# A change to a kernel

A Trainium2 kernel in raw Bass. Each change is traced through the code before it is run; then its result is given, and at the end why.

## The inputs

From the reference program:

~~~python
D_MODEL = 1024
BATCH = 1
SEQ = 512
DEPTH = 1
POOL_WIDTH = D_MODEL // 2
POOL_WINDOWS = (2, 4, 8, 16)
N_POOL_GROUPS = len(POOL_WINDOWS)
POOL_GROUP = POOL_WIDTH // N_POOL_GROUPS
N_HEADS = 8
HEAD_DIM = 64
ATTN_WIDTH = N_HEADS * HEAD_DIM
MOBA_BLOCK = 256
MOBA_TOPK = 3
Q_CHUNK = 32
D_FF = 4 * D_MODEL
N_BRANCHES = 2
IN_WIDTH = POOL_WIDTH + 3 * ATTN_WIDTH + N_BRANCHES * D_MODEL
EPS = 1e-6
NEG = -1e30
CHUNK = 64
D_CONV = D_MODEL
CONV_WIDTH = 31
SSM_EXPAND = 2
D_INNER = SSM_EXPAND * D_MODEL
N_SSM_HEADS = D_INNER // HEAD_DIM
D_STATE = 128
N_GROUPS = 4
SSM_CONV_WIDTH = 4
D_XBC = D_INNER + 2 * N_GROUPS * D_STATE
D_FF_2 = ((8 * D_MODEL // 3 + 255) // 256) * 256
IN_COLS = 2 * D_CONV + D_INNER + D_XBC + N_SSM_HEADS + 2 * D_MODEL
NORM_EPS = 1e-6
LN_EPS = 1e-5
_drawn_inputs = setup_inputs
def setup_inputs(seed=0):
    out = dict(first_inputs(seed))
    for name, value in second_inputs(seed + 1).items():
        if name != "x":
            out[name + "_2"] = value
    return out
def setup_inputs(seed=0):
    import zlib
    import numpy as np
    out = dict(_drawn_inputs(seed))
    spreads = {}
    factors = {'norm_mix_pre': 2.92,
     'b_gate': 8.0,
     'pool_scale': 3.743,
     'norm_mix_post': 3.606,
     'norm_mlp_pre': 4.129,
     'norm_mlp_post': 12.375,
     'b_ada_mix_2': 8.0,
     'norm_mix_w_2': 3.515,
     'conv_dw_b_2': 42.42,
     'conv_ln_w_2': 24.13,
     'conv_ln_b_2': 200.0,
     'ssm_conv_b_2': 59.146,
     'd_skip_2': 200.0,
     'ssm_norm_w_2': 18.254,
     'b_ada_ffn_2': 24.077,
     'norm_ffn_w_2': 8.0}
    for name, (base, spread) in spreads.items():
        noise = np.random.default_rng([zlib.crc32(name.encode()), seed]).standard_normal(out[name].shape)
        drawn = base * np.exp(spread * noise) if base else spread * noise
        out[name] = __import__('jax').numpy.asarray(drawn.astype(out[name].dtype))
    for name, factor in factors.items():
        out[name] = (out[name] * factor).astype(out[name].dtype)
    return out
~~~

## The kernel

This version passes the check below. Parts that the changes do not touch are left out, as marked.

~~~python
from contextlib import ExitStack
import numpy as np
import concourse.bass as bass
from concourse import mybir
F32 = mybir.dt.float32
F32R = mybir.dt.float32r
ACT = mybir.ActivationFunctionType
ALU = mybir.AluOpType
AX = mybir.AxisListType
P = 128
S = 512
D = 1024
# ... lines 13 to 16 left out
QT = S // P
PANEL = 16 * P
# ... lines 19 to 21 left out
GH = 8
# ... lines 23 to 25 left out
FFN_GROUPS = 2
FC = 11
# ... lines 28 to 33 left out
PAIRS = 4
P_PAIR = 0
# ... lines 36 to 46 left out
P_FFN = P_WOUT2 + 4
P_END = P_FFN + FFN_GROUPS * (FC + 8)
# ... lines 49 to 77 left out
def build(nc, x_in, w_in, cols_in, poolw_in, ada_in, c_in, out):
# ... lines 79 to 84 left out
    with ExitStack() as ctx:
        def sb(name, shape, dt=F32):
            return ctx.enter_context(nc.sbuf_tensor(name, shape, dt))
        def sem(name):
            return ctx.enter_context(nc.semaphore(name))
        gemm_bank = [ctx.enter_context(nc.psum_tensor(f"gemm_bank{b}", [P, S], F32)) for b in range(4)]
        aux = [ctx.enter_context(nc.psum_tensor(f"aux_bank{b}", [P, S], F32)) for b in range(4)]
        raw = [sb(f"w_raw{s}", [P, PANEL]) for s in range(2)]
# ... lines 93 to 100 left out
        scratch = sb("scratch", [P, 16, S])
        b_hi = nc.alloc_sbuf_tensor_at("b_hi", [P, KC, S], F32R, offset=b_at)
        b_lo = nc.alloc_sbuf_tensor_at("b_lo", [P, KC, S], F32R, offset=b_at + KC * CHUNK)
        b_raw = scratch[:, KC:2 * KC, :]
        arena_at = nc.sbuf_base
        arena = sb("arena", [P, 32, S])
        f_hi = nc.alloc_sbuf_tensor_at("f_hi", [P, FC, S], F32R, offset=arena_at)
        f_lo = nc.alloc_sbuf_tensor_at("f_lo", [P, FC, S], F32R, offset=arena_at + FC * CHUNK)
        ada_w = [arena[:, 8 + 3 * s:11 + 3 * s, :].rearrange("p a n -> p (a n)") for s in range(ADA_SLOTS)]
        c_row = arena[:, 30:32, :].rearrange("p a n -> p (a n)")
        conv_u = arena[:, 0:8, :]
        y_ssm = arena[:, 8:24, :]
        g_conv = arena[:, 24:32, :]
        g_ssm = arena[:, 0:8, :]
        ssm_out = arena[:, 16:24, :]
        ffn_t = [arena[:, 22 + s, :] for s in range(2)]
        ffn_raw = [arena[:, 24 + s, :] for s in range(2)]
        x_dt = scratch[:, 2:6, :]
        state = scratch[:, 6:9, :]
        cb = scratch[:, 9, :]
        b_t = scratch[:, 10, :]
        c_t = scratch[:, 11, :]
        b_n = sb("b_n", [P, S])[:, :]
        e_row = [scratch[:, 0, :], scratch[:, 1, :], b_t, b_n]
        ln_sq = scratch[:, 0:8, :]
        u_buf = scratch[:, 12:14, :]
# ... lines 127 to 143 stand in the diff
        x_win = [seg_pair[:, 0, :], seg_pair[:, 1, :], state[:, 2, :]]
        dt_x = scratch[0:SSM_HEADS, 4, :]
        dt_e, dt_s, dt_q = [scratch[:, 2, c * P:(c + 1) * P] for c in range(3)]
        dt_r, dt_p = [aux[3][:, c * P:(c + 1) * P] for c in range(1, 3)]
        da_t = scratch[:, 3, 0:P]
# ... lines 149 to 154 left out
        cum_g, dt_g, win_g, dec_g = [sb(n, [P, QT, GH]) for n in ("cum_g", "dt_g", "win_g", "dec_g")]
        gcol = sb("gcol", [P, GCOLS])
        shift_pair = nc.alloc_sbuf_tensor_at("shift_pair", [P, 2 * KC], F32R, offset=cum_at)
        shift_row = arena[0:2, 28, 0:2 * P]
# ... lines 159 to 171 left out
        group_root = sb("group_root", [P, GROUPS * QT])
        sq = sb("sq", [P, 2, S])
# ... lines 174 to 181 stand in the diff
        r_row = acc31[:, 1, :]
        cross = acc31[:, 1, :]
        cross_sum = row_b[:, 1, :]
        gained_sq = [tmp[:, 0, :], tmp[:, 1, :]]
# ... lines 186 to 190 left out
        step3 = [tmp[:, 0, :], tmp[:, 1, :], acc31[:, 0, :]]
        pool_step = {3: arena[:, 20, :], 5: arena[:, 21, :], 7: arena[:, 22, :]}
        new_sq = [arena[:, 23 + n, :] for n in range(7)] + [aux[3][:, :]]
        first_relu = arena[:, 21, :]
# ... lines 195 to 197 left out
        ident = sb("ident", [P, P])
        ones = sb("ones", [P, P])
# ... lines 200 to 208 left out
        w_loaded = [sem(f"w_loaded{s}") for s in range(2)]
        w_hi_ready = sem("w_hi_ready")
        w_lo_ready = sem("w_lo_ready")
        tile_done = sem("tile_done")
        bank_free = [sem(f"bank_free{b}") for b in range(4)]
# ... lines 214 to 217 left out
        w_part_ready = sem("w_part_ready")
        w_low_part = sem("w_low_part")
# ... lines 220 to 226 stand in the diff
        sq_read = sem("sq_read")
        added = [sem("added_dve"), sem("added_pool")]
# ... lines 229 to 238 left out
        s_read = sem("s_read")
        max_ready = sem("max_ready")
# ... lines 241 to 248 stand in the diff
        einsum_done = sem("einsum_done")
        gate_ready = sem("gate_ready")
# ... lines 251 to 264 left out
        mod_ready = sem("mod_ready")
# ... lines 266 to 272 stand in the diff
        cum_stored = sem("cum_stored")
# ... lines 274 to 332 left out
        ginv_ready = sem("ginv_ready")
# ... lines 334 to 340 stand in the diff
        f_hi_ready = sem("f_hi_ready")
# ... lines 342 to 344 left out
        def col(name, k):
            c = COLS[name] + k
            return cols[:, c:c + 1] if isinstance(c, int) else cols[:, bass.ds(c, 1)]
# ... lines 348 to 355 left out
        def chunk(t, k):
            if isinstance(k, int):
                return t[:, k, :]
            return t[:, bass.ds(k, 1), :].rearrange("p a n -> p (a n)")
# ... lines 360 to 363 left out
        def _(sp):
            sp.dma_start(cols[:, 0:KC], cols_in[:, 0:KC]).then_inc(gain_loaded, 16)
            for c in range(FIRST_PIECES):
                loaded = w_part_loaded[c] if c < FIRST_PIECES - 1 else w_loaded[0]
                sp.dma_start(raw[0][:, first_piece(c)], w_in[0][:, first_piece(c)]).then_inc(loaded, 16)
                for k in (2 * c, 2 * c + 1):
                    sp.dma_start(h[:, k, :], x_in[:, k, :]).then_inc(x_loaded[k], 16)
# ... lines 371 to 381 stand in the diff
            parts = [(0, k, k + 2) for k in (0, 2, 4, 6)] + [(1, 0, 2), (1, 2, 4), (1, 4, 6), (1, 6, 7), (1, 7, 8)]
            for n, first, end in parts:
                sp.wait_ge(out_raw, KC * n + end)
                sp.dma_start(out[:, first:end, HALF[n]], a_raw[:, first:end, HALF[n]]).then_inc(out_done, 16)
# ... lines 386 to 404 stand in the diff
                    pool.wait_ge(*(rounded or (w_hi_ready, 2 * i + s + 1)))
                for q in pieces:
                    w = slice(q * PANEL // LOW_PIECES, (q + 1) * PANEL // LOW_PIECES)
                    ins = pool.tensor_tensor(wlo[s][:, w], raw[s][:, w], whi[s][:, w].bitcast(F32), ALU.subtract)
                    if q == LOW_PIECES - 1:
                        ins.then_inc(w_lo_ready, 1)
            def panels_of(at, until):
                with pool.Fori(at, until) as i:
                    low_parts(i, 0)
                    low_parts(i, 1)
            pool.wait_ge(w_lo_ready, 2)
# ... lines 416 to 441 left out
            panels_of(P_CONV // 2 + 1, P_END // 2)
            if P_END % 2:
                low_parts(P_END // 2, 0)
        @block.tensor
        def _(pe):
            def high_products(bank, slot, blocks, hi, lo, ready=None, of=slice(None)):
                for n, (blk, k) in list(enumerate(blocks))[of]:
# ... lines 449 to 451 left out
                    pe.matmul(gemm_bank[bank][:, :], whi[slot][:, w], hi[:, k, :], start=(n == 0), stop=False)
                    pe.matmul(gemm_bank[bank][:, :], whi[slot][:, w], lo[:, k, :], start=False, stop=False)
            def low_products(bank, slot, blocks, hi):
                last = len(blocks) - 1
                for n, (blk, k) in enumerate(blocks):
                    mm = pe.matmul(gemm_bank[bank][:, :], wlo[slot][:, blk * P:blk * P + P], hi[:, k, :],
                                   start=False, stop=(n == last))
                mm.then_inc(tile_done, 1)
            def tile_high(i, panel, t, p_it, t_it, blocks, hi, lo, ready=None, first=False, of=slice(None)):
# ... lines 461 to 463 left out
                high_products(t % 4, panel % 2, blocks, hi, lo, ready, of)
            def tile_low(i, panel, t, p_it, blocks, hi, first=False):
                if first:
                    pe.wait_ge(w_lo_ready, panel + p_it * i + 1)
# ... lines 468 to 471 left out
            def tile_pair(tiles, hi, lo, hi_ready, lo_ready, low_weights_first):
                for n in range(len(tiles[0][5])):
                    pe.wait_ge(hi_ready[0], hi_ready[1] + n)
                    for i, panel, t, p_it, t_it, blocks in tiles:
# ... lines 476 to 481 left out
                        if low_weights_first:
                            if n == 0:
                                pe.wait_ge(w_lo_ready, panel + p_it * i + 1)
                            pe.matmul(gemm_bank[t % 4][:, :], wlo[panel % 2][:, w], hi[:, k, :], start=False, stop=False)
                if not low_weights_first:
                    for i, panel, t, p_it, t_it, blocks in tiles:
                        pe.wait_ge(w_lo_ready, panel + p_it * i + 1)
# ... lines 489 to 502 left out
            def spread(n):
                pe.wait_ge(rinv_ready, n + 1)
                for j in range(QT):
# ... lines 506 to 515 stand in the diff
                def block(k, t):
                    return slice((2 * k + t) * P, (2 * k + t + 1) * P)
# ... lines 518 to 532 left out
                def low_weights(n):
                    last = n == FIRST_PIECES - 1
                    if last:
                        pe.wait_ge(w_lo_ready, 1)
# ... lines 537 to 550 left out
            def first_sums():
                pe.wait_ge(added[0], 7)
                for j in range(QT):
                    mm = pe.matmul(aux[0][:, j:j + 1], sq_acc[:, j * P:(j + 1) * P], ones[:, 0:1],
                                   start=(j == 0), stop=(j == QT - 1), skip_group_check=True)
                mm.then_inc(sum_done, 1)
            def pair_of_heads(i, first):
                def g(j):
                    tile(i, j // 2, j, 4, 8, wide(j), a_hi, a_lo, first=j % 2 == 0)
                def third(j, part):
                    if part == 0:
                        tile_high(i, j // 2, j, 4, 8, wide(j), a_hi, a_lo, first=j % 2 == 0, of=slice(0, KC // 2))
                    elif part == 1:
                        high_products(j % 4, (j // 2) % 2, wide(j), a_hi, a_lo, of=slice(KC // 2, KC))
                    else:
                        tile_low(i, j // 2, j, 4, wide(j), a_hi, first=j % 2 == 0)
                def scores(qt):
                    if qt == 0:
                        pe.wait_ge(bank_free[0], 2 * i + 2)
                        pe.wait_ge(bank_free[1], 2 * i + 2)
                    else:
                        pe.wait_ge(s_read, 8 * i + 2 * qt)
                    n = P * (qt + 1)
                    for head in range(2):
# ... lines 575 to 603 stand in the diff
                    tile_high(0, 1, 2, 4, 8, wide(2), a_hi, a_lo, first=True)
                    first_sums()
                    tile_high(0, 1, 3, 4, 8, wide(3), a_hi, a_lo, of=slice(0, KC // 2))
                    spread(0)
                    tile_low(0, 1, 2, 4, wide(2), a_hi, first=True)
                    third(3, 1)
                    scores(0)
                    third(3, 2)
                    scores(1)
                    third(4, 0)
                    scores(2)
# ... lines 615 to 621 stand in the diff
                    g(2)
                    scores(0)
# ... lines 624 to 637 stand in the diff
                pair_of_heads(i, False)
            def branch_tiles(panel, t, k0):
# ... lines 640 to 656 left out
            with pe.Fori(0, 2) as i:
# ... lines 658 to 661 left out
            def keep_busy(bank, count):
                for _ in range(count):
                    pe.transpose(aux[bank][:, P:2 * P], ident[:, :], ident[:, :])
            def sums_of_sum(steps, squares_made=None):
# ... lines 666 to 670 left out
                for n, of in enumerate(parts):
                    for j in range(QT):
                        mm = pe.matmul(aux[0][:, j:j + 1], of[:, j * P:(j + 1) * P], ones[:, 0:1],
# ... lines 674 to 676 left out
            def keep_products(bank, count):
                for _ in range(count):
# ... lines 679 to 688 left out
            def first_four():
# ... lines 690 to 693 left out
                for n, k in enumerate(NEW_ORDER):
                    pe.wait_ge(a_hi_ready, 2 * KC + n + 1)
                    for j in range(4):
# ... lines 697 to 700 left out
                        if j < 2:
                            if n == 0:
                                pe.wait_ge(w_lo_ready, P_MLP + 1)
# ... lines 704 to 774 left out
            def first_three():
                three = [(P_DT, T_DT, 0), (P_GRP, T_GRP, 0), (P_GRP, T_GRP + 1, 1)]
                for k in range(KC):
                    pe.wait_ge(a_hi_ready, 3 * KC + k + 1)
                    for panel, t, j in three:
# ... lines 780 to 784 left out
                        if k == 0:
                            pe.wait_ge(w_lo_ready, panel + 1)
# ... lines 787 to 814 left out
            def ssm_group(i, first):
                def g(j):
                    tile(i, P_GRP + j // 2, T_GRP + j, 8, 16, [(2 * k + j % 2, k) for k in range(KC)], a_hi, a_lo,
                         first=j % 2 == 0)
                def third(n):
                    j, part = 12 + n // 3, n % 3
                    blocks = [(2 * k + j % 2, k) for k in range(KC)]
                    if part == 0:
                        tile_high(i, P_GRP + j // 2, T_GRP + j, 8, 16, blocks, a_hi, a_lo, first=j % 2 == 0,
                                  of=slice(0, KC // 2))
                    elif part == 1:
                        high_products((T_GRP + j) % 4, (P_GRP + j // 2) % 2, blocks, a_hi, a_lo, of=slice(KC // 2, KC))
                    else:
                        tile_low(i, P_GRP + j // 2, T_GRP + j, 8, blocks, a_hi, first=j % 2 == 0)
# ... lines 829 to 907 left out
            def gate_tile(j, thirds=(0, 1, 2)):
                blocks = [(2 * k + j % 2, k) for k in range(KC)]
                if 0 in thirds:
                    tile_high(0, P_GATE + j // 2, T_GATE + j, 0, 0, blocks, a_hi, a_lo, first=j % 2 == 0,
                              of=slice(0, KC // 2))
# ... lines 913 to 926 left out
            pe.matmul(aux[1][:, :], ones[:, :], u_sum, start=True, stop=True).then_inc(mean_spread, 1)
# ... lines 928 to 988 left out
            def first_ffn_pair():
                slot = P_FFN % 2
                for k in range(KC):
                    pe.wait_ge(a_hi_ready, A_USE_FFN + k + 1)
                    for t in (T_FFN, T_FFN + 1):
# ... lines 994 to 998 left out
                        if k == 0:
                            pe.wait_ge(w_lo_ready, P_FFN + 1)
# ... lines 1001 to 1083 left out
            pe.wait_ge(w_lo_ready, p_last + 1)
# ... lines 1085 to 1100 left out
        def _(act):
            def round_weights(i, panel, p_it, tile_t, t_it):
                act.wait_ge(w_loaded[panel % 2], 16 * (panel // 2 + 1) + 16 * (p_it // 2) * i)
                if tile_t:
                    act.wait_ge(tile_done, tile_t + t_it * i)
                act.activation(whi[panel % 2][:, :], raw[panel % 2][:, :], ACT.Copy).then_inc(w_hi_ready, 1)
# ... lines 1107 to 1115 left out
            def load_ada(piece, slot):
                act.dma_start(ada_w[slot], ada_in[bass.ds(piece, 1)].rearrange("a p n -> (a p) n")) \
                    .then_inc(ada_loaded[slot], 16)
# ... lines 1119 to 1123 left out
            for n in range(FIRST_PIECES):
                part = first_piece(n)
                act.wait_ge(w_part_loaded[n] if n < FIRST_PIECES - 1 else w_loaded[0], 16)
                act.activation(whi[0][:, part], raw[0][:, part], ACT.Copy) \
# ... lines 1128 to 1133 left out
            round_weights(0, 1, 0, 0, 0)
# ... lines 1135 to 1137 left out
            with act.Fori(0, PAIRS) as i:
                def exps(qt):
                    n = P * (qt + 1)
                    for head in range(2):
                        u = 2 * qt + head
# ... lines 1143 to 1163 stand in the diff
            act.dma_start(c_row, c_in.to_broadcast([P, D])).then_inc(c_loaded, 16)
            for b in range(4):
                act.wait_ge(bank_free[b], 1 + 2 * PAIRS)
            for m in range(KC):
                for k in (8 + m, m):
                    act.activation(gates[:, k, :], gates[:, k, :], ACT.Sigmoid, bias=col("b_gate", k)) \
                        .then_inc(gate_ready, 1)
                act.wait_ge(tile_done, T_BRANCH + m + 1)
                act.activation(y_attn[:, m, :], gemm_bank[m % 4][:, :], ACT.Copy).then_inc(bank_free[m % 4], 1)
                if m % 4 == 3:
                    round_weights(0, P_BRANCH + 2 + m // 4, 0, T_BRANCH + m + 1, 0)
# ... lines 1175 to 1178 left out
            for m in range(KC):
                act.wait_ge(m_ready, m + 1)
                act.activation(a_hi[:, m, :], a_raw[:, m, :], ACT.Copy).then_inc(a_hi_ready, 1)
                if m % 4 == 3:
                    round_weights(0, P_WOUT + m // 4, 0, T_BRANCH + 8 + m + 1, 0)
# ... lines 1184 to 1187 left out
            for i in range(2):
                for j in range(4):
# ... lines 1190 to 1194 left out
                    if 4 * i + j in (1, 3, 5):
                        round_weights(i, P_WOUT + 2 + j // 2, 2, T_WOUT + j + 1, 4)
            roots(1, sum_done, 2)
            round_weights(0, P_MLP + 1, 0, T_MLP, 0)
            act.wait_ge(r_second, 1)
            act.activation(r_row, aux[0][:, :], ACT.Copy).then_inc(r_copied, 1)
# ... lines 1201 to 1208 left out
            round_weights(0, P_MLP + 2, 0, T_MLP + 2, 0)
# ... lines 1210 to 1215 left out
            def mlp(i, first, last):
                for j in range(8):
# ... lines 1218 to 1227 left out
                    if first and j == 1:
                        round_weights(0, P_MLP + 3, 0, T_MLP + 4, 0)
                    elif j % 2 == 1 and not (first and j == 3):
                        round_weights(i, P_MLP + 2 + j // 2, 8, t + 1, 16)
                for j in range(8):
# ... lines 1233 to 1245 left out
                    if last and j == KC - 1:
                        act.wait_ge(w_loaded[P_GRP % 2], 16 * (P_GRP // 2 + 1))
                        act.wait_ge(tile_done, T_DT)
                        for of, ready in ((slice(0, PANEL // 2), first_half), (slice(PANEL // 2, PANEL), w_hi_ready)):
                            act.activation(whi[P_GRP % 2][:, of], raw[P_GRP % 2][:, of], ACT.Copy).then_inc(ready, 1)
                    elif j % 2 == 1:
                        round_weights(i, P_MLP + 6 + j // 2, 8, t + 1, 16)
            mlp(0, True, False)
            with act.Fori(1, MLP_GROUPS - 1) as i:
# ... lines 1255 to 1271 left out
            act.activation(dt_x, gemm_bank[T_DT % 4][0:SSM_HEADS, :], ACT.Identity,
                           bias=cols[0:SSM_HEADS, COLS["dt_bias"]:COLS["dt_bias"] + 1]).then_inc(bank_free[T_DT % 4], 1)
# ... lines 1274 to 1281 stand in the diff
                act.activation(dec_t[:, :], aux[2][:, P:2 * P], ACT.Exp).then_inc(win_ready2, 1)
                act.activation(win_t[:, :], win_t[:, :], ACT.Exp).then_inc(win_ready2, 1)
                act.wait_ge(cum_step, 1)
                act.dma_start(cum_dram, cum[:, :]).then_inc(cum_stored, 16)
            def ssm_group(i, first, last):
                def grp_round(j):
                    round_weights(i, P_GRP + j // 2 + 2, 8, T_GRP + j + 1, 16)
# ... lines 1289 to 1293 left out
                def load_rows(k):
                    at = GH * i + 2 * k
                    heads = cum_dram[at:at + 2, :] if isinstance(at, int) else cum_dram[bass.ds(at, 2), :]
# ... lines 1297 to 1305 left out
                for q in range(2):
                    src = bank_of(2 * q + 1)
                    act.activation(u_buf[:, q, :], src, ACT.Sigmoid).then_inc(freed(2 * q + 1), 1)
# ... lines 1309 to 1320 left out
                def c4_end(n):
                    j = 4 + n
                    act.wait_ge(freed(j), free_value(T_GRP + j) + 4 * i)
                    if n < 4:
# ... lines 1325 to 1329 left out
                        act.activation(chunk(y_ssm, 4 * i + n), e_row[n % 2], ACT.Copy).then_inc(xcopy, 1)
# ... lines 1331 to 1343 left out
                act.activation(chunk(g_conv, 2 * i), src, ACT.Copy).then_inc(freed(10), 1)
                act.wait_ge(bt_done, i + 1)
                act.activation(b_n, aux[2][:, :], ACT.Copy).then_inc(bn_ready, 1)
                src = bank_of(11)
                act.activation(chunk(g_conv, 2 * i + 1), src, ACT.Copy).then_inc(freed(11), 1)
# ... lines 1349 to 1370 left out
                def z_copy(q):
                    src = bank_of(12 + q)
                    act.activation(zbuf[q], src, ACT.Copy).then_inc(freed(12 + q), 1)
# ... lines 1374 to 1388 left out
                for q in range(2):
                    act.wait_ge(u_sum_step, 2 * i + q + 1)
                    act.activation(chunk(conv_u, 2 * i + q), aux[q][:, :], ACT.Copy).then_inc(uc_ready, 1)
# ... lines 1392 to 1404 left out
            def after(p, t):
                round_weights(0, p + 2, 0, t + 2, 0)
# ... lines 1407 to 1416 left out
            def store_gate(j):
                t = T_GATE + j
                act.wait_ge(tile_done, t + 1)
                act.activation(g_ssm[:, j, :], gemm_bank[t % 4][:, :], ACT.Copy).then_inc(bank_free[t % 4], 1)
# ... lines 1421 to 1449 left out
            for k in range(KC):
                act.activation(g_conv[:, k, :], g_conv[:, k, :], ACT.Sigmoid).then_inc(gc_ready, 1)
# ... lines 1452 to 1458 stand in the diff
                if m < 3:
# ... lines 1460 to 1464 left out
            for m in range(2):
                for j in range(2):
                    t = T_GATE2 + 2 * m + j
                    act.wait_ge(tile_done, t + 1)
                    act.activation(g_ssm[:, 4 + 2 * m + j, :], gemm_bank[t % 4][:, :], ACT.Sigmoid) \
                        .then_inc(bank_free[t % 4], 1)
                after(P_GATE2 + m, T_GATE2 + 2 * m)
                for k in range(4 * m, 4 * m + 4):
                    act.wait_ge(yop_raw, k + 1)
                    act.activation(b_hi[:, k, :], b_raw[:, k, :], ACT.Copy).then_inc(b_hi_ready, 1)
            for k in range(KC):
                act.wait_ge(yop_raw, KC + k + 1)
                act.activation(a_hi[:, k, :], a_raw[:, k, :], ACT.Copy).then_inc(a_hi_ready, 1)
            for m in range(4):
                for j in range(2):
                    t = T_SSM + 2 * m + j
                    act.wait_ge(tile_done, t + 1)
                    act.activation(ssm_out[:, 2 * m + j, :], gemm_bank[t % 4][:, :], ACT.Copy).then_inc(bank_free[t % 4], 1)
                after(P_SSM + m, T_SSM + 2 * m)
            for m in range(4):
                for k in range(2 * m, 2 * m + 2):
                    act.wait_ge(merged, k + 1)
                    act.activation(b_hi[:, k, :], b_raw[:, k, :], ACT.Copy).then_inc(b_hi_ready, 1)
                after(P_SSM + 4 + m, T_SSM + 8 + 2 * m)
            load_table(ACT.Sqrt)
            act.activation(shift_pair[:, :].rearrange("p (k n) -> p k n", n=2)[:, :, 0], mod[:, 24:24 + KC],
                           ACT.Copy).then_inc(shift_ready, 1)
# ... lines 1492 to 1500 left out
            for k in range(KC):
# ... lines 1502 to 1504 left out
                if k == 0:
                    act.wait_ge(shift_done, 1)
                    act.activation(shift_row, aux[2][0:2, 0:2 * P], ACT.Copy).then_inc(shift_read, 1)
            def ffn_up(grp, i, j, p_it, t_it, n_it):
# ... lines 1509 to 1523 left out
                act.activation(chunk(f_hi, kk), ffn_raw[(FC * grp + j) % 2], ACT.Copy).then_inc(f_hi_ready, 1)
# ... lines 1525 to 1551 left out
        def _(dve):
# ... lines 1553 to 1590 left out
            for n in range(FIRST_PIECES):
# ... lines 1592 to 1596 left out
                ins = dve.tensor_tensor(wlo[0][:, part], raw[0][:, part], whi[0][:, part].bitcast(F32), ALU.subtract)
                ins.then_inc(w_lo_ready if last else w_low_part, 1)
# ... lines 1599 to 1608 left out
            for n in range(FIRST_PIECES):
# ... lines 1610 to 1616 stand in the diff
            with dve.Fori(0, PAIRS) as i:
# ... lines 1618 to 1621 left out
                dve.scalar_tensor_tensor(q_s, gemm_bank[0][:, :], HEAD ** -0.5, r_row, ALU.mult, ALU.mult) \
                    .then_inc(bank_free[0], 1)
                store(1, k_s)
                store(2, v_s)
                for qt in range(QT + 1):
                    if qt < QT:
                        n = P * (qt + 1)
                        for head in range(2):
                            u = 2 * qt + head
                            dve.wait_ge(s_done, 8 * i + u + 1)
                            dve.scalar_tensor_tensor(probs[head][:, qt, 0:n], dist[:, S - n:S],
                                                     slopes[:, bass.ds(2 * i + head, 1)],
                                                     aux[head][:, 0:n], ALU.mult, ALU.add).then_inc(s_read, 1)
                        for head in range(2):
                            u = 2 * qt + head
                            dve.wait_ge(s_read, 8 * i + u + 1)
                            dve.tensor_reduce(neg_max[:, u:u + 1], probs[head][:, qt, 0:n], AX.X, ALU.max, negate=True) \
# ... lines 1639 to 1644 stand in the diff
                            u = 2 * qt - 2 + head
                            dve.wait_ge(exp_ready, 8 * i + u + 1)
                            dve.reciprocal(row_inv[:, u:u + 1], row_sum[:, u:u + 1]).then_inc(inv_step, 1)
                        for head in range(2):
                            u = 2 * qt - 2 + head
# ... lines 1650 to 1655 stand in the diff
                store(7, chunk(gates, 4 * i + 3))
                dve.wait_ge(b_hi_ready, i + 1)
# ... lines 1658 to 1660 left out
            dve.wait_ge(bank_free[3], 1 + 2 * PAIRS)
# ... lines 1662 to 1759 left out
            def add_mod(i):
                dve.wait_ge(ada_used, ADA_PIECES * i + ADA_PIECES)
                dve.tensor_tensor(mod[:, bass.ds(12 * i, 12)] if not isinstance(i, int) else mod[:, 12 * i:12 * i + 12],
                                  mod_part[:, :],
                                  cols[:, bass.ds(COLS["b_ada"] + 12 * i, 12)], ALU.add).then_inc(mod_ready, 1)
# ... lines 1765 to 1828 left out
            with dve.Fori(1, MLP_GROUPS - 1) as i:
# ... lines 1830 to 1867 left out
            def softplus_steps():
                n = 0
                def step(ins):
                    nonlocal n
# ... lines 1872 to 1878 stand in the diff
                step(dve.tensor_tensor(dt_q, dt_s, dt_s, ALU.mult))
# ... lines 1880 to 1895 left out
            def ssm_group(i, first, last):
# ... lines 1897 to 1902 left out
                def taps(count, chunks=(0, 1)):
                    for _ in range(count):
# ... lines 1905 to 1914 left out
                dve.tensor_copy(gcol[:, :], cols[:, bass.ds(COLS["group"] + GCOLS * i, GCOLS)]).then_inc(gcol_ready, 1)
                def head_columns():
                    for dst, src in ((cum_g, cum_t), (dt_g, dt_t), (win_g, win_t), (dec_g, dec_t)):
                        dve.tensor_copy(dst[:, :, :],
                                        src[:, :].rearrange("p (c h) -> p c h", c=QT)[:, :, bass.ds(GH * i, GH)]) \
# ... lines 1920 to 1962 left out
                def x_window(c):
# ... lines 1964 to 1967 left out
                    dve.tensor_tensor(dst.rearrange("p (h f) -> p h f", h=GH), a, b, ALU.mult).then_inc(xw_ready, 1)
# ... lines 1969 to 2095 left out
            for k in range(KC + 1):
                if k < KC:
# ... lines 2098 to 2104 left out
                    dve.tensor_tensor(ssm_out[:, k, :], ssm_out[:, k, :], g_ssm[:, k, :], ALU.mult).then_inc(ssm_step, 1)
# ... lines 2106 to 2235 left out
def weight_stream(v):
    def pick(w, chunks):
        return np.concatenate([w[:, c * P:(c + 1) * P] for c in chunks], axis=1)
    w_in, up, down = v["w_in"], v["w_up"], v["w_down"]
# ... lines 2240 to 2260 left out
    for g in range(FFN_GROUPS):
        chunks = range(FC * g, FC * g + FC)
        stream.append(panels(pick(ffn, [c + half for c in chunks for half in (0, FFN_GROUPS * FC)]), KC, 2))
        rows = np.zeros((16 * P, D), np.float32)
# ... lines 2265 to 2309 left out
~~~

## The check

Each version is built for the chip and then run in the instruction-level simulator with its race detector on. The run must end, and the outputs must be finite and agree with the reference within bounds. A version can fail by a data race, a semaphore race, a deadlock, NaN or inf, wrong values, a read of memory that it has not written, or a refusal by the build. The simulator fills memory that was never written with NaN and refuses most reads of bytes that still belong to an earlier tile.

## Change 1, to the kernel above

~~~diff
--- before.py
+++ after.py
@@ -127,17 +127,19 @@
         gates = arena[:, 0:16, :]
         y = arena[:, 0:8, :]
         pool_x = arena[:, 16:20, :]
-        probs = [arena[:, 20:24, :], scratch[:, 4:8, :]]
-        probs_t = [arena[:, 24:28, :], scratch[:, 12:16, :]]
+        probs = [arena[:, 21:25, :], scratch[:, 4:8, :]]
+        turned_p = [arena[:, 20:24, :], scratch[:, 3:7, :]]
+        probs_t = [arena[:, 25:29, :].rearrange("k t n -> k (t n)"), scratch[:, 12:16, :].rearrange("k t n -> k (t n)")]
+        probs_by = [of.rearrange("k (p t j e) -> k j t p e", p=QT, t=QT, j=QT) for of in probs_t]
         y_attn = arena[:, 20:28, :]
-        q_s = arena[:, 28, :]
-        k_s = arena[:, 29, :]
-        v_s = arena[:, 30, :]
-        v_n = arena[:, 31, :]
+        q_s = arena[:, 29, :]
+        k_s = arena[:, 30, :]
+        v_s = arena[:, 31, :]
         win = [arena[:, 28, :], arena[:, 29, :]]
         tmp = sb("tmp", [P, 2, S])
         acc31 = sb("acc31", [P, 2, S])
         sq_acc = acc31[:, 0, :]
+        turned_v, v_raw = tmp[:, 0, :], tmp[:, 1, :]
         first_sq = arena[:, 0:8, :]
         seg_pair = scratch[:, 14:16, :]
         ln_sum = b_n
@@ -174,8 +176,12 @@
         dist_at = nc.sbuf_base
         row_b = sb("row_b", [P, 2, S])
         dist = nc.alloc_sbuf_tensor_at("dist", [P, S], F32, offset=dist_at)
+        v_n = row_b[:, 1, :]
         row_pair = [acc31, row_b, seg_pair]
         seg = [row_pair[hh // 2 % 3][:, hh % 2, :] for hh in range(GH)]
+        v_dram = nc.dram_tensor("v_turned_rows", [P, QT, P], F32, kind="Internal").ap()
+        probs_dram = [nc.dram_tensor(f"probs_turned_rows{head}", [P, QT, QT, P], F32, kind="Internal").ap()
+                      for head in range(2)]
         cum_dram = nc.dram_tensor("cum_rows", [SSM_HEADS, S], F32, kind="Internal").ap()
         sq_sum = dist[:, :]
         y_sq = [sq[:, 0, :], sq[:, 1, :], tmp[:, 0, :], tmp[:, 1, :]]
@@ -220,7 +226,6 @@
         first_squares = sem("first_squares")
         poolw_loaded = sem("poolw_loaded")
         consts = sem("consts")
-        const_step = sem("const_step")
         dve_consts = sem("dve_consts")
         sq_ready = sem("sq_ready")
         sum_done = sem("sum_done")
@@ -241,8 +246,11 @@
         exp_ready = sem("exp_ready")
         inv_step = sem("inv_step")
         probs_ready = sem("probs_ready")
-        t_done = sem("t_done")
-        t_read = sem("t_read")
+        turned = sem("turned")
+        turned_stored = sem("turned_stored")
+        probs_moved = sem("probs_moved")
+        v_moved = sem("v_moved")
+        v_ready = sem("v_ready")
         pv_done = sem("pv_done")
         win_step = sem("win_step")
         win_ready = sem("win_ready")
@@ -266,7 +274,6 @@
         gain2_ready = sem("gain2_ready")
         decay_ready = sem("decay_ready")
         da_ready = sem("da_ready")
-        abs_ready = sem("abs_ready")
         exp_dt_ready = sem("exp_dt_ready")
         dt_step = sem("dt_step")
         cum_step = sem("cum_step")
@@ -334,7 +341,6 @@
         gspread_done = sem("gspread_done")
         yop_raw = sem("yop_raw")
         gc_ready = sem("gc_ready")
-        gs_ready = sem("gs_ready")
         ssm_step = sem("ssm_step")
         merged = sem("merged")
         f_raw = sem("f_raw")
@@ -371,11 +377,47 @@
             sp.dma_start(raw[1][:, :], w_in[1]).then_inc(w_loaded[1], 16)
             sp.dma_start(cols[:, KC:NCOL], cols_in[:, KC:NCOL]).then_inc(params_loaded, 16)
             sp.dma_start(poolw[:, :, :], poolw_in).then_inc(poolw_loaded, 16)
-            with sp.Fori(1, P_END // 2) as i:
-                for s in range(2):
-                    sp.wait_ge(w_lo_ready, 2 * i + s - 1)
-                    sp.dma_start(raw[s][:, :], w_in[bass.ds(2 * i + s, 1)].rearrange("a p n -> (a p) n")) \
-                        .then_inc(w_loaded[s], 16)
+            def load(m, slot):
+                sp.wait_ge(w_lo_ready, m - 1)
+                sp.dma_start(raw[slot][:, :], w_in[bass.ds(m, 1)].rearrange("a p n -> (a p) n")) \
+                    .then_inc(w_loaded[slot], 16)
+            def store_turned(i, qt, count):
+                sp.wait_ge(turned, 9 * i + count)
+                for head in range(2):
+                    sp.dma_start(probs_dram[head][:, :, qt, :], turned_p[head][:, qt, :].rearrange("k (g x) -> k g x", g=QT)) \
+                        .then_inc(turned_stored, 16)
+            def move_turned(first, end):
+                for head in range(2):
+                    to = probs_t[head].rearrange("k (p t x) -> k p t x", p=QT, t=QT)[:, :, first:end, :] \
+                        .rearrange("k p t x -> k p (t x)")
+                    rows = probs_dram[head].rearrange("(p k) g t x -> k p g t x", p=QT)[:, :, :, first:end, :] \
+                        .rearrange("k p g t x -> k p g (t x)")
+                    for g in range(QT):
+                        sp.dma_start(to[32 * g:32 * g + 32], rows[:, :, g, :]).then_inc(probs_moved, 16)
+            load(2, 0)
+            with sp.Fori(0, PAIRS) as i:
+                load(4 * i + 3, 1)
+                load(4 * i + 4, 0)
+                store_turned(i, 0, 2)
+                store_turned(i, 1, 4)
+                sp.wait_ge(turned, 9 * i + 5)
+                sp.dma_start(v_dram, turned_v.rearrange("k (g x) -> k g x", g=QT)).then_inc(turned_stored, 16)
+                store_turned(i, 2, 7)
+                sp.wait_ge(turned_stored, 16 * 9 * i + 16 * 7)
+                rows = v_dram.rearrange("(p k) g x -> k p g x", p=QT)
+                for g in range(QT):
+                    sp.dma_start(v_raw[32 * g:32 * g + 32, :].rearrange("k (p x) -> k p x", p=QT), rows[:, :, g, :]) \
+                        .then_inc(v_moved, 16)
+                move_turned(0, 3)
+                load(4 * i + 5, 1)
+                store_turned(i, 3, 9)
+                sp.wait_ge(turned_stored, 16 * 9 * i + 16 * 9)
+                move_turned(3, 4)
+                load(4 * i + 6, 0)
+            load(4 * PAIRS + 3, 1)
+            with sp.Fori(2 * PAIRS + 2, P_END // 2) as i:
+                load(2 * i, 0)
+                load(2 * i + 1, 1)
             if P_END % 2:
                 sp.wait_ge(w_lo_ready, P_END - 2)
                 sp.dma_start(raw[0][:, :], w_in[P_END - 1]).then_inc(w_loaded[0], 16)
@@ -386,19 +428,21 @@
             sp.wait_ge(out_done, 16 * len(parts))
         @block.gpsimd
         def _(pool):
-            pool.memset(ones[:, :], 1.0).then_inc(const_step, 1)
-            pool.wait_ge(const_step, 1)
+            pool.memset(ones[:, :], 1.0).then_inc(consts, 1)
+            pool.wait_ge(consts, 1)
             pool.affine_select(out=ident[:, :], in_=ones[:, :], compare_op=ALU.is_equal, fill=0.0, base=0,
                                pattern=[[-1, P]], channel_multiplier=1).then_inc(consts, 1)
             pool.iota(dist[:, :], [[-1, S]], base=S - P, channel_multiplier=1,
-                      allow_small_or_imprecise_dtypes=True).then_inc(const_step, 1)
-            pool.wait_ge(const_step, 2)
+                      allow_small_or_imprecise_dtypes=True).then_inc(consts, 1)
+            pool.wait_ge(consts, 3)
             pool.affine_select(out=dist[:, :], in_=dist[:, :], compare_op=ALU.is_ge, fill=MASKED, base=S - P,
                                pattern=[[-1, S]], channel_multiplier=1).then_inc(consts, 1)
             pool.iota(recip_count[:, :], [[1, 16]], base=1, channel_multiplier=0,
                       allow_small_or_imprecise_dtypes=True).then_inc(consts, 1)
             pool.affine_select(out=causal[:, :], in_=ones[:, :], compare_op=ALU.is_ge, fill=0.0, base=0,
                                pattern=[[1, P]], channel_multiplier=-1).then_inc(consts, 1)
+            for of in turned_p:
+                pool.memset(of[:, 0:3, :], 0.0).then_inc(consts, 1)
             def low_parts(i, s, pieces=range(LOW_PIECES), rounded=None):
                 if 0 in pieces:
                     pool.wait_ge(w_loaded[s], 16 * i + 16)
@@ -506,10 +550,10 @@
                     mm = pe.matmul(aux[1][:, j * P:(j + 1) * P], rinv[:, j:j + 1].to_broadcast([P, P]), ident[:, :],
                                    start=True, stop=True)
                 mm.then_inc(r_ready, 1)
-            pe.wait_ge(consts, 1)
+            pe.wait_ge(consts, 2)
             for _ in range(24):
                 pe.transpose(aux[3][:, 0:P], ident[:, :], ident[:, :])
-            pe.wait_ge(consts, 3)
+            pe.wait_ge(consts, 5)
             def first_pair():
                 def chunks(n):
                     return (2 * n, 2 * n + 1)
@@ -575,29 +619,15 @@
                         hp = slice(HEAD * head, HEAD * head + HEAD)
                         pe.matmul(aux[head][:, 0:n], q_s[hp, qt * P:(qt + 1) * P], k_s[hp, 0:n],
                                   start=True, stop=True).then_inc(s_done, 1)
-                def turn_v():
-                    pe.wait_ge(bank_free[2], 2 * i + 2)
-                    for t in range(QT):
-                        mm = pe.transpose(aux[2][:, t * P:(t + 1) * P], v_s[:, t * P:(t + 1) * P], ident[:, :])
-                    mm.then_inc(t_done, 1)
-                def turn_probs(n):
-                    head, j = n % 2, n // 2
-                    if n < 2:
-                        pe.wait_ge(probs_ready, 8 * i + 7 + head)
-                    if n >= 1:
-                        pe.wait_ge(t_read, 9 * i + n)
-                    bank = aux[0 if n % 2 == 0 else 2]
-                    for qt in range(j, QT):
-                        mm = pe.transpose(bank[:, qt * P:(qt + 1) * P], probs[head][:, qt, j * P:(j + 1) * P], ident[:, :])
-                    mm.then_inc(t_done, 1)
                 def values():
-                    pe.wait_ge(t_read, 9 * i + 9)
+                    pe.wait_ge(v_ready, i + 1)
+                    pe.wait_ge(probs_moved, 16 * 16 * i + 16 * 16)
                     pe.wait_ge(b_lo_ready, i + 1)
                     for j in range(QT):
                         for head in range(2):
                             hp = slice(HEAD * head, HEAD * head + HEAD)
                             mm = pe.matmul(aux[3][hp, j * P:S], v_n[:, j * P + HEAD * head:j * P + HEAD * head + HEAD],
-                                           probs_t[head][:, j, j * P:S], start=(j == 0), stop=(j == QT - 1))
+                                           probs_by[head][:, j, j:QT, :, :], start=(j == 0), stop=(j == QT - 1))
                     mm.then_inc(pv_done, 2)
                 if first:
                     first_pair()
@@ -615,7 +645,6 @@
                     third(4, 1)
                     scores(3)
                     third(4, 2)
-                    turn_v()
                 else:
                     tile_pair([(i, 0, j, 4, 8, wide(j)) for j in range(2)], a_hi, a_lo,
                               (a_hi_ready, 1), (a_lo_ready, 1), False)
@@ -624,14 +653,8 @@
                     for part in range(3):
                         third(3, part)
                         scores(part + 1)
-                    turn_v()
                     g(4)
-                turned_behind = ((), (), (0, 1), (2,), (3,), (4,), (5,), (6, 7), ()) if first else \
-                    ((0,), (1,), (2,), (3,), (4,), (5,), (6,), (7,), ())
-                for n in range(9):
-                    third(5 + n // 3, n % 3)
-                    for m in turned_behind[n]:
-                        turn_probs(m)
+                g(5), g(6), g(7)
                 values()
             pair_of_heads(0, True)
             with pe.Fori(1, PAIRS) as i:
@@ -1143,21 +1166,14 @@
                         act.wait_ge(max_ready, 8 * i + u + 1)
                         act.activation(probs[head][:, qt, 0:n], probs[head][:, qt, 0:n], ACT.Exp, bias=neg_max[:, u:u + 1],
                                        accum_out=row_sum[:, u:u + 1]).then_inc(exp_ready, 1)
-                def turned(n):
-                    head, j = n % 2, n // 2
-                    act.wait_ge(t_done, 9 * i + 2 + n)
-                    bank = aux[0 if n % 2 == 0 else 2]
-                    act.activation(probs_t[head][:, j, j * P:S], bank[:, j * P:S], ACT.Copy).then_inc(t_read, 1)
                 round_weights(i, P_PAIR + 2, 4, 2, 8)
                 exps(0), exps(1), exps(2)
                 round_weights(i, P_PAIR + 3, 4, 4, 8)
                 exps(3)
-                act.wait_ge(t_done, 9 * i + 1)
-                act.activation(v_n, aux[2][:, :], ACT.Copy).then_inc(t_read, 1)
-                for n in range(GH):
-                    turned(n)
-                    if n == 3:
-                        round_weights(i, P_PAIR + 4, 4, 6, 8)
+                act.wait_ge(v_moved, 16 * QT * i + 16 * QT)
+                act.activation(v_n.rearrange("k (c p e) -> k c p e", c=QT, p=QT),
+                               v_raw.rearrange("k (p c e) -> k c p e", p=QT, c=QT), ACT.Copy).then_inc(v_ready, 1)
+                round_weights(i, P_PAIR + 4, 4, 6, 8)
                 round_weights(i, P_PAIR + 5, 4, 8, 8)
                 act.wait_ge(pv_done, 2 * i + 2)
                 act.activation(chunk(b_hi, i), aux[3][:, :], ACT.Copy).then_inc(b_hi_ready, 1)
@@ -1274,8 +1290,8 @@
             round_weights(0, P_DT + 2, 0, T_DT + 1, 0)
             def exp_steps():
                 act.wait_ge(dtt_done, 1)
-                act.activation(dt_e, aux[2][:, 0:P], ACT.Abs).then_inc(abs_ready, 1)
-                act.wait_ge(abs_ready, 1)
+                act.activation(dt_e, aux[2][:, 0:P], ACT.Abs).then_inc(exp_dt_ready, 1)
+                act.wait_ge(exp_dt_ready, 1)
                 act.activation(dt_e, dt_e, ACT.Exp, scale=-1.0).then_inc(exp_dt_ready, 1)
             def window_exps():
                 act.wait_ge(last_ready, 1)
@@ -1452,7 +1468,7 @@
             for j in range(4):
                 t = T_GATE + j
                 act.wait_ge(bank_free[t % 4], free_value(t))
-                act.activation(g_ssm[:, j, :], g_ssm[:, j, :], ACT.Sigmoid).then_inc(gs_ready, 1)
+                act.activation(g_ssm[:, j, :], g_ssm[:, j, :], ACT.Sigmoid)
             for m in range(4):
                 if m:
                     after(P_CONV + m, T_CONV + 2 * m)
@@ -1610,7 +1626,7 @@
                 part = first_piece(n)
                 ins = dve.tensor_tensor(wlo[1][:, part], raw[1][:, part], whi[1][:, part].bitcast(F32), ALU.subtract)
             ins.then_inc(w_lo_ready, 1)
-            dve.wait_ge(consts, 3)
+            dve.wait_ge(consts, 8)
             dve.reciprocal(recip_count[:, :], recip_count[:, :]).then_inc(dve_consts, 1)
             dve.wait_ge(dve_consts, HEADS + 3)
             root_row(0)
@@ -1639,6 +1655,9 @@
                                 .then_inc(max_ready, 1)
                     if qt == 3:
                         store(3, chunk(pool_x, i))
+                        dve.wait_ge(bank_free[2], 2 * i + 2)
+                        dve.transpose(turned_v.rearrange("q (g c e) -> q c g e", g=QT, c=QT),
+                                      v_s.rearrange("q (c g e) -> q c g e", c=QT, g=QT)).then_inc(turned, 1)
                     if qt >= 1:
                         n = P * qt
                         for head in range(2):
@@ -1650,6 +1669,12 @@
                             dve.wait_ge(inv_step, 8 * i + u + 1)
                             dve.tensor_scalar(probs[head][:, qt - 1, 0:n], probs[head][:, qt - 1, 0:n], row_inv[:, u:u + 1],
                                               None, ALU.mult).then_inc(probs_ready, 1)
+                        for head in range(2):
+                            u = 2 * qt - 2 + head
+                            dve.wait_ge(probs_ready, 8 * i + u + 1)
+                            dve.transpose(turned_p[head][:, qt - 1, :].rearrange("k (g j e) -> k j g e", g=QT, j=QT)[:, 0:qt, :, :],
+                                          probs[head][:, qt - 1, 0:n].rearrange("q (j g e) -> q j g e", j=qt, g=QT)) \
+                                .then_inc(turned, 1)
                 store(4, chunk(gates, 4 * i))
                 store(5, chunk(gates, 4 * i + 1))
                 store(6, chunk(gates, 4 * i + 2))
@@ -1872,7 +1897,7 @@
                     ins.then_inc(dt_step, 1)
                     n += 1
                     dve.wait_ge(dt_step, n)
-                dve.wait_ge(exp_dt_ready, 1)
+                dve.wait_ge(exp_dt_ready, 2)
                 step(dve.tensor_scalar(dt_s, dt_e, 2.0, None, ALU.add))
                 step(dve.reciprocal(dt_r, dt_s))
                 step(dve.tensor_tensor(dt_s, dt_r, dt_e, ALU.mult))
~~~

### Trace

1. Hunks in order.
- a: `probs[0]` moves to arena 21:25, `probs_t[0]` to 25:29, q/k/v to rows 29, 30, 31. New: `turned_p` (arena 20:24, scratch 3:7), `probs_by`, and `turned_v`, `v_raw` in `tmp`.
- b: `v_n` moves to `row_b[:, 1]`; DRAM tensors `v_dram`, `probs_dram`.
- c to f: semaphores `const_step`, `t_done`, `t_read`, `abs_ready`, `gs_ready` go; five new ones come.
- g: the SP loop is rebuilt with stores to DRAM and loads back.
- h: Pool counts everything on `consts` and zeroes `turned_p[:, 0:3]`.
- i: PE `consts` waits become 2 and 5.
- j to l: PE transposes removed; `values` waits on `v_ready`, `probs_moved` and reads `probs_by`.
- m: ACT reorders `v_raw` into `v_n`.
- n, r: `exp_dt_ready` counts two.
- o: an increment is dropped.
- p, q: DVE waits `consts` 8; DVE transposes of V and probs.

2. `consts`. Pool increments: ones 1, ident 2, iota 3, dist mask 4, `recip_count` 5, `causal` 6, memsets 7 and 8. PE's old 1 (ident) becomes 2 and its old 3 (`recip_count`) becomes 5. DVE's 8 is the total. Waits for 2, 3 and 5 fall between increments of one engine only, so the producer is fixed. `exp_dt_ready` gets Abs 1 and Exp 2, and DVE waits 2. No printed line waits on `gs_ready`.

3. `turned` per trip, in DVE order. Loop qt=1 gives 1, 2; qt=2 gives 3, 4; qt=3 gives V as 5, then 6, 7; qt=4 gives 8, 9. SP waits 2, 4, 5, 7, 9 plus 9i, which match. At i=3 the last is 36.

4. `turned_stored`. Several DMAs share it, so can a partial count meet a wait? At `16 * 9 * i + 16 * 7` SP has issued 2+2+1+2 = 7 DMAs and no more, since it is the sole issuer and blocks there. The Trainium skill, DMA: Bandwidth & Descriptors, warns about shared counts only while further DMAs are in flight; here 112 and 144 are full sums. `v_moved` 64 per trip is full, and the next trip's V loads follow V's transpose, after PE `values`. `probs_moved` is 8+8 DMAs = 256 per trip, and PE waits only on that total.

5. Overlap of `turned_p[h][qt]` with `probs[h][qt-1]`: arena 20+qt is `probs[0]` row qt-1. The transpose into row qt overwrites the source of the previous transpose, on DVE, with `probs_ready` and `inv_step` waits between. In the same trip this is a write after a read on one in-order engine. ACT's exp on that row is ordered by `exp_ready`.

6. Next trip: DVE writes `probs[h][qt]` (`turned_p` row qt+1) while SP's store of that row from trip i-1 might be open? Chain: `turned_stored` 144, `move_turned(3, 4)`, `probs_moved` 256, PE `values`, PE `scores` of trip i, `s_done`, DVE write. Also DVE waits `b_hi_ready` i+1. Closed. The same chain covers `turned_v`, row 20, `v_raw` (ACT read, `v_ready`, `values`) and the DRAM rows. `probs_t` is rewritten in trip i+1 only after `turned`, which follows scores issued behind `values`.

7. Within a trip: the store of `turned_p` row qt reads the bytes while DVE works. Row 1 (arena 21) is stored after `turned` 4; DVE writes it no more that trip. Row 3 (arena 23) is `probs[0][2]`, written by transpose 8 and stored after 9. Row 2 (arena 22) is stored after 7. No later writer appears.

8. The stores read whole 512-column rows, but the transpose writes only `[:, 0:qt]` of j. The Pool memset covers rows 0:3, row 3 is fully written. Is the memset ordered with earlier users of arena 20:23 and scratch 3:6? `pool_step` uses arena 20 to 22 and `first_relu` arena 21; their lines are left out. DVE waits `consts` 8 before the loop. `first_sq` is arena 0:8. What else lives in scratch 3:6 at the start may be in lines left out. Leftover columns hold finite probabilities, and `values` reads only t ≥ j.

9. Layout. The Trainium skill, VectorE: DVE Perf Modes, gives 32×32 block transposes. Source partition q = 32p + a, column (j, g, e). Output partition 32p + e, column (g, j, a). DRAM `[(p k), g, t, x=(j a)]`; the move puts k at partition 32g + k and column (p, t, j, a). `probs_by[:, j, t, p, e]` then has partition = key in chunk j and column t·128 + 32p + a, the query. Correct. V: partition 32g + k, column (p, c, a), reordered by ACT to (c, p, a): key by feature 32p + a. Correct. `(t x)` merges are contiguous on both sides (t stride 128).

10. Legality. The matmul moving operand has three free dims, at most 512 elements; the DVE transposes use 4-D patterns. The Trainium skill does not say whether the builder accepts these.

11. Removed waits on PE. `turn_probs` waited `t_read`, `probs_ready`; `turn_v` waited `bank_free[2]`, now on DVE. `scores(0)` of trip i+1 overwrites `aux[0]`, `aux[1]` after DVE read them in trip i: ordered through `values`. `values` writes `aux[3]` after `b_lo_ready` i+1, unchanged. `v_n` rewrite in trip i+1 follows `v_moved`, behind `values`.

12. Deadlock, trip 0. SP: load 2 needs `w_lo_ready` 1, load 3 needs 2, load 4 needs 3 (panel 2 split; rounding needs `tile_done` 2). Then `turned` 2, 4, 5, 7 need scores up to 3, which PE issues amid tile 4 (panel 2, high weights). `scores(3)` needs `s_read` 6 only. ACT: exps 0 to 2, round panel 3 (loaded, `tile_done` 4), exps(3), then `v_moved`. DVE gives `turned` 7 in loop qt=3, needing exps(2), and `store(3)` needing tile 3. Met. Load 5 needs panel 3 split by Pool. `turned` 9 needs exps(3). ACT rounds panel 4 at `tile_done` 6, then panel 5 at 8; load 5 is already issued. Load 6 needs panel 4 split, after `v_moved` and tile 5. PE g(5) needs a free bank 1, g(6), g(7) banks 2, 3 and panel 3: met without `values`. Trips 1 to 3 repeat with 4i; after load 18 comes 19, then `Fori(10, …)` loads 20, 21. No cycle.

13. `v_n` in `row_b[:, 1]` equals `cross_sum`, and `tmp` equals `gained_sq`, `step3`; their users are left out and lie outside the pair loop by name.

14. Weighing. No certain fault is found. Counts, layouts and the load order hold. The open points are builder acceptance of the 4-D transposes, same-engine ordering in step 5, and early use of scratch 3:6. The riskiest new access is DVE rewriting `probs` rows that SP stores as `turned_p`, closed by `sp.wait_ge(turned_stored, 16 * 9 * i + 16 * 9)` through `probs_moved`. The forecast is a pass.

Verdict before the run: it passes the check (chance of passing: 62 in 100).

### Result

The version passed the check. It also gave the right result on a Trainium2 chip.

## Why change 1 passed

A near version read memory that it had not written, or went out of bounds:

~~~text
RuntimeError: Attempt to read data for sbuf tensor arena (id: 19) accessed memory that's partially uninitialized
~~~

From that version to this one:

~~~diff
--- before.py
+++ after.py
@@ -442,4 +442,6 @@
             pool.affine_select(out=causal[:, :], in_=ones[:, :], compare_op=ALU.is_ge, fill=0.0, base=0,
                                pattern=[[1, P]], channel_multiplier=-1).then_inc(consts, 1)
+            for of in turned_p:
+                pool.memset(of[:, 0:3, :], 0.0).then_inc(consts, 1)
             def low_parts(i, s, pieces=range(LOW_PIECES), rounded=None):
                 if 0 in pieces:
@@ -1625,5 +1627,5 @@
                 ins = dve.tensor_tensor(wlo[1][:, part], raw[1][:, part], whi[1][:, part].bitcast(F32), ALU.subtract)
             ins.then_inc(w_lo_ready, 1)
-            dve.wait_ge(consts, 5)
+            dve.wait_ge(consts, 8)
             dve.reciprocal(recip_count[:, :], recip_count[:, :]).then_inc(dve_consts, 1)
             dve.wait_ge(dve_consts, HEADS + 3)
~~~

The weakest place is the store in `store_turned`. It sends the whole row `turned_p[head][:, qt, :]`, 512 columns, to DRAM, while the DVE transpose fills only `[:, 0:qt, :, :]` of j. Rows 0, 1 and 2 therefore get 128, 256 and 384 columns from the transpose, and only row 3 gets all 512.

For head 0 the rows are arena 20 to 23. Row 20 lies outside `probs[0]`, so the pair loop leaves 384 of its columns unwritten. Rows 21 and 22 hold `probs[0]` rows 0 and 1, written over columns 0:128 and 0:256. The transposes write in the `(g j e)` layout, the first 64 and 96 columns of each block of 128, so the `probs` writes cover 64 further columns in each row, and 192 and 64 columns stay unwritten.

The rule comes from the message and the check: a DMA's read of unwritten SBUF bytes, as in this store, is refused, even though `values` later uses only `probs_by[head][:, j, j:QT, :, :]`. The near version had no memset and stopped on `arena` as "partially uninitialized". The message names no instruction; the first store of row 20 is the likely reader.

`pool.memset(of[:, 0:3, :], 0.0)` fills exactly those three rows for both heads. `dve.wait_ge(consts, 8)` waits for the total of the eight Pool increments, so both memsets end before any DVE write in the loop, and SP's stores follow through `turned`. The near version on a chip: not run. The unwritten columns are likely never consumed there.

The trace in hindsight. Step 8 decided it: it saw whole-row stores against partial transposes and closed the gap with the memset and the wait on `consts` 8, counted in step 2.

Step 8 has one phrase that holds only in part: "Leftover columns hold finite probabilities". Row 20 outside the transposed 128 columns holds the memset's zeros, as do the untouched columns of rows 21 and 22; only 64 leftover columns in each of those two rows hold probabilities. Step 1 mislabels the last hunks: the transpose of `probs` is hunk r, and `dve.wait_ge(exp_dt_ready, 2)` is hunk s.

Steps 8 and 13 rested on left-out lines (earlier users of scratch 3:6, `tmp`, `row_b`), and step 12 on the unprinted definition of `store`. The pass settles builder acceptance of the 4-D operands in step 10, and shows that the race detector accepts the same-engine overwrite in step 5 and the memset's placement.

To carry over. When a change adds a DMA that copies a whole staging row filled by a triangular or partial write, count the columns written before the first copy. Check that a fill covers the rest and that a wait orders the fill before the partial writes.
